# A change to a kernel

A Trainium2 kernel in Tile for eight cores. Each change is traced through the code before it is run; then its result is given, and at the end why.

## The inputs

From the reference program:

~~~python
D_MODEL = 2048
BATCH = 1
SEQ = 256
DEPTH = 1
CHUNK = 64
M_WIDTH = D_MODEL // 2
R_WIDTH = D_MODEL - M_WIDTH
M_HEADS = 4
M_HEAD_DIM = M_WIDTH // M_HEADS
R_BLOCKS = 8
R_BLOCK_DIM = R_WIDTH // R_BLOCKS
CONV_WIDTH = 4
LRU_C = 8.0
N_GROUPS = 4
EXPERTS_PER_GROUP = 8
N_EXPERTS = N_GROUPS * EXPERTS_PER_GROUP
TOP_K = 2
D_EXPERT = D_MODEL // 4
MOE_BLOCK = 128
EPS = 1e-6
IN_SPLITS = [M_WIDTH, M_WIDTH, M_WIDTH, M_WIDTH, M_HEADS, M_HEADS, R_WIDTH, R_WIDTH]
IN_WIDTH = sum(IN_SPLITS)
kernel_name = 'hybrid_mlstm_rglru_hmoe_block'
_first_inputs = setup_float32
_narrow_inputs = setup_float32
~~~

The reference program's inputs, by name, type and shape, before any split over the cores:

~~~text
x: bfloat16 [1, 256, 2048]
c: bfloat16 [1, 2048]
w_ada: bfloat16 [1, 2048, 12288]
b_ada: bfloat16 [1, 12288]
w_in: bfloat16 [1, 2048, 6152]
b_gates: bfloat16 [1, 8]
conv_qk: bfloat16 [1, 4, 2048]
mh_norm_g: bfloat16 [1, 1024]
lru_conv_w: bfloat16 [1, 4, 1024]
lru_conv_b: bfloat16 [1, 1024]
w_lru_a: bfloat16 [1, 8, 128, 128]
b_lru_a: bfloat16 [1, 1024]
w_lru_x: bfloat16 [1, 8, 128, 128]
b_lru_x: bfloat16 [1, 1024]
lru_lambda: bfloat16 [1, 1024]
lru_norm_g: bfloat16 [1, 1024]
w_out: bfloat16 [1, 2048, 2048]
w_group: bfloat16 [1, 2048, 4]
b_group: bfloat16 [1, 4]
w_router: bfloat16 [1, 2048, 32]
b_router: bfloat16 [1, 32]
w_e_gate: bfloat16 [1, 32, 2048, 512]
w_e_up: bfloat16 [1, 32, 2048, 512]
w_e_down: bfloat16 [1, 32, 512, 2048]
final_g: bfloat16 [2048]
~~~

## The kernel

This version passes the check below. Parts that the changes do not touch are left out, as marked.

~~~python
import numpy as np
from contextlib import ExitStack
from concourse import bass, mybir
BF = mybir.dt.bfloat16
F32 = mybir.dt.float32
I32 = mybir.dt.int32
OP = mybir.AluOpType
AF = mybir.ActivationFunctionType
AX = mybir.AxisListType
A4 = ("core_a", "core_b")
A8 = ("core_a", "core_b", "hbm")
ALL = [list(range(8))]
EPS = 1e-6
LN64 = 4.1588830833596715
def input_shard_spec():
    return {
        "mh_norm_g": (None, A4),
        "lru_conv_w": (None, None, A4),
        "lru_conv_b": (None, A4),
        "b_lru_a": (None, A4),
        "b_lru_x": (None, A4),
        "lru_lambda": (None, A4),
# ... lines 23 to 30 left out
def kernel(tc, ins, outs):
    nc = tc.nc
    V, S, G, T, Y = nc.vector, nc.scalar, nc.gpsimd, nc.tensor, nc.sync
    NU = 5
    NF = 12
# ... lines 36 to 47 left out
    pid = nc.partition_id()
    h4 = pid // 2
    par = pid % 2
    with tc.sbuf_pool(name="cst", bufs=1) as cst, tc.sbuf_pool(name="wring", bufs=11) as wring, \
            tc.sbuf_pool(name="big", bufs=3) as big, tc.sbuf_pool(name="sm", bufs=2) as sm, \
            tc.psum_pool(name="pa", bufs=4) as pa, tc.psum_pool(name="pb", bufs=4) as pb:
        def bank(pool=pb):
            return pool.tile([128, 512], F32, name="bank")
        def wtile():
            return wring.tile([128, 4096], BF, name="w")
        def bigt(dt=BF):
            return big.tile([128, 4096], BF, name="bigt")
        ag1 = cst.tile([128, 8, 4], F32, name="ag1")
        agh = cst.tile([128, 8, 42], F32, name="agh")
        yall = cst.tile([128, 8, 2, 256], BF, name="yall")
        x1all = cst.tile([128, 8, 2, 256], BF, name="x1all")
        lgall = cst.tile([128, 8, 2, 37], F32, name="lgall")
        rs = yall
        fin = x1all
        fss = cst.tile([128, 8, 2], F32, name="fss")
        stream = []
        def dep(inst, other, sync=False):
            tc.add_manual_dep(inst.ins, other.ins.name, mybir.DependencyInfo(mybir.DependencyClass.Sync if sync else mybir.DependencyClass.NoSync, mybir.DependencyReason.DATA), reason="order")
        def bulk1(out, in_, **kw):
            d = Y.dma_start(out=out, in_=in_, **kw)
            if len(stream) >= 4:
                dep(d, stream[-4], True)
            stream.append(d)
        def bulk(out, in_, split, n=4, **kw):
            for q in range(n):
                if split == 1 and out.shape[1] == 2 and n == 4:
                    o, i = out[:, q // 2, (q % 2) * 1024:(q % 2 + 1) * 1024], in_[:, q // 2, (q % 2) * 1024:(q % 2 + 1) * 1024]
                else:
                    w = out.shape[1] // n
                    o, i = out[:, q * w:(q + 1) * w], in_[:, q * w:(q + 1) * w]
                bulk1(o, i, **kw)
        def table(name, after):
            p = S.preload_act_table_set(name)
            if after is not None:
                dep(p, after)
            return p
        cT = cst.tile([128, 16], BF, name="cT")
        Y.dma_start(out=cT[:], in_=ins["c"][0].rearrange("(p a) -> p a", a=16))
        brow2 = cst.tile([2, 256], BF, name="brow2")
        prow = cst.tile([14, 256], BF, name="prow")
        cq = ins["conv_qk"][0].rearrange("j (g c) -> j g c", g=2)
        Y.dma_start(out=prow[0:4, :], in_=cq[:, 0, bass.ds(h4 * 256, 256)])
        x_sb = big.tile([128, 2, 2048], BF, name="bigt")
        xv = ins["x"][0].rearrange("(t p) c -> p t c", p=128)
        Y.dma_start(out=x_sb[:, 0], in_=xv[:, 0])
        Y.dma_start(out=x_sb[:, 1], in_=xv[:, 1])
        idf = cst.tile([128, 128], F32, name="idf")
        G.memset(idf[:], 0.0)
        G.affine_select(out=idf[:], in_=idf[:], compare_op=OP.not_equal, fill=1.0, base=0, pattern=[[-1, 128]], channel_multiplier=1)
        brow = cst.tile([6, 256], BF, name="brow")
        G.dma_start(out=brow[:], in_=ins["b_ada"][0].rearrange("(s r c) -> s r c", s=6, r=8)[:, bass.ds(pid, 1), :].rearrange("s r c -> s (r c)"))
        G.dma_start(out=brow2[:], in_=ins["b_ada"][0].rearrange("(s h r c) -> s h r c", s=6, h=4, r=2)[5, bass.ds(h4, 1)].rearrange("h r c -> (h r) c"))
        G.dma_start(out=prow[4:8, :], in_=cq[:, 1, bass.ds(h4 * 256, 256)])
        for i, n in enumerate(["mh_norm_g", "lru_conv_b", "b_lru_a", "b_lru_x", "lru_lambda", "lru_norm_g"]):
            G.dma_start(out=prow[8 + i:9 + i, :], in_=ins[n][:])
        G.dma_start(out=prow[0:4, :], in_=ins["lru_conv_w"][0], cond=par > 0)
        wav = ins["w_ada"][0].rearrange("(p a) (s r c) -> p a s r c", p=128, s=6, r=8)
        wada = {}
        def load_ada(s):
            t = wtile()
            v = t[:].rearrange("p (a c) -> p a c", c=256)
            bulk(v, wav[:, :, s, bass.ds(pid, 1), :].rearrange("p a r c -> p a (r c)"), 8)
            wada[s] = v
        load_ada(1)
        load_ada(0)
        wr = cst.tile([128, 2, 36], BF, name="wr")
        bg = cst.tile([1, 8], BF, name="bg")
        brt = cst.tile([1, 36], BF, name="brt")
        fgb = cst.tile([128, 256], BF, name="fgb")
        wlr = cst.tile([128, 2, 2, 128], BF, name="wlr")
        oh = cst.tile([128, 192], F32, name="oh")
        xsh = cst.tile([128, 2, 256], BF, name="xsh")
        wiv = ins["w_in"][0].rearrange("(a p) c -> p a c", p=128)
        c0 = par * 4104
        def load_in(c, cond=None, n=4):
            t = wtile()
            v = t[:].rearrange("p (a c) -> p a c", c=256)
            kw = dict(n=n) if cond is None else dict(cond=cond, n=n)
            bulk(v, wiv[:, :, bass.ds(c, 256)], 8, **kw)
            return v
        evn = par < 1
        wA = load_in(h4 * 256 + c0)
        wB = load_in(h4 * 256 + c0 + 1024)
        wg = cst.tile([128, 16, 8], BF, name="wg")
        Y.dma_start(out=wg[:], in_=wiv[:, :, 4096:4104])
        G.dma_start(out=oh[:], in_=sel_tab[bass.ds(pid, 1), :].rearrange("o c -> (o c)").partition_broadcast(128))
        G.dma_start(out=bg[:], in_=ins["b_gates"][:])
        Y.dma_start(out=wlr[:, 0], in_=ins["w_lru_a"][0].rearrange("n c d -> c n d"), cond=par > 0)
        Y.dma_start(out=wlr[:, 1], in_=ins["w_lru_x"][0].rearrange("n c d -> c n d"), cond=par > 0)
        wC = load_in(h4 * 256 + 2048, evn, 2)
        wD = load_in(h4 * 256 + 3072, evn, 2)
        for q, w in enumerate((wC, wD)):
            bulk(w, wav[:, :, 5, bass.ds(h4 * 2 + q, 1), :].rearrange("p a r c -> p a (r c)"), 8, n=1, cond=par > 0)
        Y.dma_start(out=xsh[:], in_=xv[:, :, bass.ds(pid * 256, 256)])
        G.dma_start(out=wr[:, :, 0:4], in_=ins["w_group"][0].rearrange("(i p) c -> p i c", p=128))
        G.dma_start(out=wr[:, :, 4:36], in_=ins["w_router"][0].rearrange("(i p) c -> p i c", p=128))
        G.dma_start(out=brt[:, 0:4], in_=ins["b_group"][:])
        G.dma_start(out=brt[:, 4:36], in_=ins["b_router"][:])
        load_ada(3)
        load_ada(4)
        load_ada(2)
        wo_t = wtile()
        wo = wo_t[:].rearrange("p (a c) -> p a c", c=256)
        bulk(wo, ins["w_out"][0].rearrange("(a p) c -> p a c", p=128), 8)
        Y.dma_start(out=fgb[:], in_=ins["final_g"][:].partition_broadcast(128))
        def load_whole(e, cond=None):
            kw = {} if cond is None else dict(cond=cond)
            tl = []
            for k, n_ in enumerate(("w_e_gate", "w_e_up", "w_e_down")):
                src = ins[n_][0][bass.ds(e, 1)].rearrange("r a b -> (r a) b").rearrange("(a p) f -> p a f", p=128)
                n = 8 if k < 2 else 2
                for q in range(2):
                    t = wtile()
                    v = t[:].rearrange("p (a f) -> p a f", a=n)
                    bulk(v, src[:, q * n:(q + 1) * n, :], n // 2, **kw)
                    tl.append(v)
            return tl
        def load_half(e, cond=None, pieces=4):
            kw = dict(n=pieces) if cond is None else dict(cond=cond, n=pieces)
            tl = []
            for k, n_ in enumerate(("w_e_gate", "w_e_up", "w_e_down")):
                src = ins[n_][0][bass.ds(e, 1)].rearrange("r a b -> (r a) b")
                t = wtile()
                if k < 2:
                    v = t[:].rearrange("p (a f) -> p a f", f=256)
                    bulk(v, src.rearrange("(a p) f -> p a f", p=128)[:, :, bass.ds(par * 256, 256)], 8, **kw)
                else:
                    v = t[:].rearrange("p (a f) -> p a f", f=2048)
                    bulk(v, src.rearrange("(h a p) f -> p h a f", p=128, a=2)[:, bass.ds(par, 1)].rearrange("p h a f -> p (h a) f"), 1, **kw)
                tl.append(v)
            return tl
        wex0 = load_whole(pid)
        wex1 = load_half(h4 + 8)
        idb = cst.tile([128, 128], BF, name="idb")
        V.tensor_copy(idb[:], idf[:])
        onef = cst.tile([128, 128], F32, name="onef")
        V.memset(onef[:], 1.0)
        zrow = cst.tile([1, 128], BF, name="zrow")
        V.memset(zrow[:], 0.0)
        oneb = cst.tile([128, 256], BF, name="oneb")
        V.memset(oneb[:], 1.0)
        e6 = cst.tile([6, 6, 2], BF, name="e6")
        V.memset(e6[:], 0.0)
        V.tensor_copy(e6[:, :, 0], idf[0:6, 0:6])
        upf = cst.tile([128, 128], F32, name="upf")
        G.affine_select(out=upf[:], in_=onef[:], compare_op=OP.is_ge, fill=0.0, base=0, pattern=[[1, 128]], channel_multiplier=-1)
        sub = cst.tile([128, 128], BF, name="sub")
        G.affine_select(out=sub[:], in_=oneb[:, 0:128], compare_op=OP.is_gt, fill=0.0, base=0, pattern=[[1, 128]], channel_multiplier=-1)
        neg = cst.tile([128, 128], F32, name="neg")
        V.tensor_scalar(neg[:], upf[:], -1e30, 1e30, OP.mult, OP.add)
        iot = cst.tile([128, 256], BF, name="iot")
        G.iota(iot[:], pattern=[[1, 256]], base=1, channel_multiplier=0, allow_small_or_imprecise_dtypes=True)
        epst = cst.tile([128, 3], F32, name="epst")
# ... lines 206 to 209 left out
        def rsq(out, ssum, scale, tb=None):
            i = S.activation(out, ssum, AF.Ln, bias=eps, scale=scale)
            if tb is not None:
                dep(i, tb)
            return S.activation(out, out, AF.Exp, scale=-0.5)
        with tc.collective(replica_groups=ALL, sems=11, shared_outs=[ag1[:], agh[:], yall[:], x1all[:], lgall[:], fss[:]]) as cc:
            ct = sm.tile([128, 16], F32, name="ct")
# ... lines 217 to 220 left out
            cs = sm.tile([128, 16], F32, name="cs")
            V.tensor_tensor(cs[:], ct[:], cT[:], OP.mult)
            chl = cst.tile([128, 16, 2], BF, name="chl")
            V.tensor_copy(chl[:, :, 0], cs[:])
            V.tensor_tensor(chl[:, :, 1], cs[:], chl[:, :, 0], OP.subtract)
            mod = cst.tile([128, 6, 2], F32, name="mod")
            def adaln(segs, after=None):
                p = bank()
                pv = p[:, 0:24].rearrange("p (s i k) -> p s i k", s=6, i=2)
                for s in segs:
                    for i in range(2):
                        m = T.matmul(pv[:, s, i, :], brow[:, i * 128:(i + 1) * 128], e6[:, s, :], start=True, stop=False)
                        if after is not None:
                            dep(m, after)
                        for a in range(16):
                            after_ = T.matmul(pv[:, s, i, :], wada[s][:, a, i * 128:(i + 1) * 128], chl[:, a, :], start=False, stop=(a == 15))
                lo, hi = min(segs), max(segs) + 1
                V.tensor_reduce(mod[:, lo:hi, :].rearrange("p s i -> p (s i)"), pv[:, lo:hi].rearrange("p s i k -> p (s i) k"), AX.X, OP.add)
                return after_
            ss = cst.tile([128, 3], F32, name="ss")
            rst = cst.tile([128, 2], F32, name="rst")
            sq = big.tile([128, 2, 2048], BF, name="bigt")
# ... lines 243 to 253 left out
            for g in range(4):
                pt = bank(pa)
                pv = pt[:].bitcast(BF).rearrange("p (a t c) -> p a t c", a=4, t=2)
                for k in range(4):
                    for t in range(2):
                        i = T.transpose(pv[:, k, t, :], xn[:, t, (4 * g + k) * 128:(4 * g + k + 1) * 128], idb[:])
                        if lastT is not None:
                            dep(i, lastT)
                        lastT = i
                if g % 2 == 0:
                    V.tensor_copy(xT_t[:, g * 1024:(g + 1) * 1024], pt[:].bitcast(BF))
                elif g == 1:
                    S.copy(xT_t[:, g * 1024:(g + 1) * 1024], pt[:].bitcast(BF))
                else:
                    V.tensor_copy(xT_t[:, 3072:3584], pt[:].bitcast(BF)[:, 0:512])
                    S.copy(xT_t[:, 3584:4096], pt[:].bitcast(BF)[:, 512:1024])
                if g == 1:
                    lastT = adaln([0], lastT)
            my1 = cst.tile([128, 4], F32, name="my1")
# ... lines 273 to 277 left out
            pc = cst.tile([128, 2, 14], F32, name="pc")
# ... lines 279 to 289 left out
            dg = mx.tile([128, 2, 2, 4, 128], BF, name="dg")
# ... lines 291 to 294 left out
            rawA = mx.tile([128, 2, 259], BF, name="rawA")
            rawB = mx.tile([128, 2, 259], BF, name="rawB")
# ... lines 297 to 307 left out
            ls = cst.tile([128, 2], F32, name="ls")
            lab = sm.tile([128, 2], F32, name="lab")
# ... lines 310 to 328 left out
            def conv(k, raw, p, after=None):
                for i in range(2):
                    for j in range(4):
                        m = T.matmul(p[:, i * 256:(i + 1) * 256], dg[:, k, i, j, :], raw[:, i, j:j + 256], start=(j == 0), stop=(j == 3))
                        if after is not None:
                            dep(m, after)
                            after = None
                return m
# ... lines 337 to 344 left out
            ysend = cst.tile([128, 2, 256], BF, name="ysend")
            payh = cst.tile([128, 42], F32, name="payh")
            G.memset(payh[:], 0.0)
            gm = mx.tile([128, 2, 2, 4], F32, name="gm")
            V.tensor_tensor(gm[:].rearrange("p t k c -> p (t k) c"), gp[:, 0:16].rearrange("p (t c) -> p t c", c=4),
                            oh[:, 32:36].unsqueeze(1).broadcast_to([128, 4, 4]), OP.mult)
            gif = mx.tile([128, 2, 2], F32, name="gif")
            V.tensor_reduce(gif[:].rearrange("p t k -> p (t k)"), gm[:].rearrange("p t k c -> p (t k) c"), AX.X, OP.add)
            ig, fg = gif[:, :, 0], gif[:, :, 1]
            lf = mx.tile([128, 2], F32, name="lf")
            ab = mx.tile([128, 2], F32, name="ab")
# ... lines 356 to 361 left out
            lfb = mx.tile([128, 2, 128], F32, name="lfb")
# ... lines 363 to 365 left out
            def cums(after):
                dep(T.matmul(fp[:, 0:1], upf[:], lf[:, 0:1], start=True, stop=True), after)
                T.matmul(fp[:, 1:2], onef[:], lf[:, 0:1], start=True, stop=False)
                T.matmul(fp[:, 1:2], upf[:], lf[:, 1:2], start=False, stop=True)
                T.matmul(fp[:, 256:384], lfb[:, 0], upf[:], start=True, stop=True)
                T.matmul(fp[:, 384:512], lfb[:, 0], onef[:], start=True, stop=False)
                return T.matmul(fp[:, 384:512], lfb[:, 1], upf[:], start=False, stop=True)
            m = inproj(wB, rawB, m, cums)
            xr = mx.tile([128, 2, 256], F32, name="xr")
            xrb = mx.tile([128, 2, 256], BF, name="xrb")
# ... lines 376 to 378 left out
            ac = mx.tile([128, 2], F32, name="ac")
            V.tensor_tensor(ac[:], ig, fp[:, 0:2], OP.subtract)
            acb = mx.tile([128, 2], F32, name="acb")
            V.tensor_scalar(acb[:], ac[:], -LN64, None, OP.add)
            dgA = mx.tile([128, 2, 128], F32, name="dgA")
            for t in range(2):
                V.tensor_scalar(dgA[:, t], idf[:], ac[:, t:t + 1], None, OP.mult)
            wrf = cst.tile([128, 2, 36], F32, name="wrf")
            G.tensor_copy(wrf[:], wr[:])
            b8 = cst.tile([1, 36], F32, name="b8")
            G.tensor_scalar(b8[:], brt[:], 0.125, None, OP.mult)
            with tc.If(evn) as cnd:
# ... lines 391 to 393 left out
                zer = mx.tile([128, 256], F32, name="zer")
                V.memset(zer[:], 0.0)
                M = mx.tile([128, 256], F32, name="M")
                V.tensor_tensor_scan(M[:], ap[:, 0:256], zer[:], 0.0, OP.max, OP.max)
                X = mx.tile([128, 3, 128], F32, name="X")
# ... lines 399 to 401 left out
                E = mx.tile([128, 3, 128], F32, name="E")
                dep(S.activation(E[:, 0:2], X[:, 0:2], AF.Exp, bias=acb[:, 0:1], scale=-1.0), tb)
                S.activation(E[:, 2], X[:, 2], AF.Exp, bias=acb[:, 1:2], scale=-1.0)
                emb = mx.tile([128, 256], F32, name="emb")
# ... lines 406 to 410 left out
                for k, p in enumerate((cvA, cvB)):
                    th = mx.tile([128, 512], F32, name=f"th{k}")
                    lastk = S.activation(th[:], p[:], AF.Tanh, scale=0.5)
                    dep(lastk, tb)
                    qt = mx.tile([128, 2, 256], BF, name=f"qk{k}")
# ... lines 416 to 418 left out
                va = mx.tile([128, 2, 256], BF, name="va")
# ... lines 420 to 433 left out
                P = mx.tile([128, 3, 128], BF, name="P")
                V.tensor_tensor(P[:].rearrange("p a c -> p (a c)"), sp[:, 0:384], E[:].rearrange("p a c -> p (a c)"), OP.mult)
                og = mx.tile([128, 2, 256], F32, name="og")
                gh = mx.tile([128, 2], F32, name="gh")
                V.tensor_scalar(gh[:], pc[:, :, 8], 0.5, None, OP.mult)
                def oproj(i, lo, hi, p, after):
                    for a in range(lo, hi):
                        m = T.matmul(p[:, 0:256], wD[:, a, i * 128:(i + 1) * 128], hnT[:, a], start=(a == 0), stop=(a == 15))
                        if after is not None:
                            dep(m, after)
                            after = None
                    return m
# ... lines 446 to 451 left out
                den = mx.tile([128, 256], F32, name="den")
                d2 = mx.tile([128, 256], BF, name="d2")
# ... lines 454 to 459 left out
                nsq = mx.tile([128, 2, 256], BF, name="nsq")
# ... lines 461 to 474 left out
                ng = mx.tile([128, 2, 256], F32, name="nog")
# ... lines 476 to 488 left out
            with cnd.Else():
                hb = mx.tile([128, 2, 2], F32, name="hb")
# ... lines 491 to 493 left out
                for k in range(2):
                    p = bank()
                    tt = mx.tile([128, 2, 256], F32, name=f"tg{k}")
# ... lines 497 to 511 left out
                aa = mx.tile([128, 2, 256], F32, name="og")
# ... lines 513 to 515 left out
                ge = mx.tile([128, 2, 256], F32, name="th0")
                gq = mx.tile([128, 2, 256], F32, name="th1")
                V.scalar_tensor_tensor(gq[:], gr, 0.044715, gr, OP.mult, OP.mult)
                V.scalar_tensor_tensor(gq[:], gq[:], 1.0, gr, OP.add, OP.mult)
                tl_ = mx.tile([128, 2, 256], F32, name="tl")
# ... lines 521 to 537 left out
                ysq = mx.tile([128, 2, 256], BF, name="nsq")
                sp = bank()
                rr = mx.tile([128, 2, 256], F32, name="nog")
# ... lines 541 to 551 left out
            lt = lts.enter_context(tc.sbuf_pool(name="lt", bufs=2, reuse_waits="tile"))
            inc = cc.remote_dma_broadcast_einops(yall[:], ysend[:], remote_sem=cc.sems[1], repeat="R p i c -> S p R i c")
            lastT = adaln([3])
            shb = lt.tile([128, 2, 128], F32, name="shb2", bufs=1)
# ... lines 556 to 565 left out
            sc2 = cst.tile([128, 2], F32, name="sc2")
            V.tensor_scalar(sc2[:], mod[:, 4, :], 1.0, None, OP.add)
            wsc = cst.tile([128, 2, 36], F32, name="wsc")
# ... lines 569 to 571 left out
            xshT = cst.tile([128, 2, 256], F32, name="xshT")
# ... lines 573 to 585 left out
            x1T = cst.tile([128, 2, 256], F32, name="x1T")
            x1b = cst.tile([128, 2, 256], BF, name="x1b")
            sqT = lt.tile([128, 2, 256], F32, name="sqT", bufs=1)
            xsT = lt.tile([128, 2, 256], BF, name="xsT", bufs=1)
            pay = cst.tile([128, 2, 37], F32, name="pay")
# ... lines 591 to 630 left out
            rot = [0]
            def nxt():
                rot[0] += 1
                return P8[5 + rot[0] % 3]
            cc.wait_inc(cc.sems[2], inch, acquire=[agh[:]])
            lb = lt.tile([128, 36], F32, name="lb", bufs=1)
            V.tensor_reduce(lb[:], agh[:, :, 2:38].rearrange("p r c -> p c r"), AX.X, OP.add)
            cc.wait_inc(cc.sems[4], incl, acquire=[lgall[:]])
            lg = lt.tile([128, 2, 37], F32, name="lg", bufs=1)
            V.tensor_reduce(lg[:].rearrange("p t c -> p (t c)"), lgall[:].rearrange("p r t c -> p (t c) r"), AX.X, OP.add)
            r2 = cst.tile([128, 2], F32, name="r2")
            rsq(r2[:], lg[:, :, 36], 1.0 / 2048, tbr)
            L = lt.tile([128, 2, 36], F32, name="L", bufs=1)
            lgb = lt.tile([128, 2], BF, name="lgb", bufs=1)
# ... lines 645 to 650 left out
            gx = lt.tile([128, 2], F32, name="gx", bufs=1)
            V.tensor_reduce(gx[:], L[:, :, 0:4], AX.X, OP.max)
            ge = lt.tile([128, 2, 4], F32, name="gexp", bufs=1)
            V.tensor_tensor(ge[:], L[:, :, 0:4], gx[:].unsqueeze(2).broadcast_to([128, 2, 4]), OP.subtract)
            pen = lt.tile([128, 2, 4], F32, name="pen", bufs=1)
            V.tensor_scalar(pen[:], ge[:], 0.0, -1e30, OP.is_lt, OP.mult)
            S.activation(ge[:], ge[:], AF.Exp)
            Lm = lt.tile([128, 2, 4, 8], F32, name="Lm", bufs=1)
            for t in range(2):
                V.tensor_tensor(Lm[:, t], L[:, t, 4:36].rearrange("p (g e) -> p g e", g=4), pen[:, t].unsqueeze(2).broadcast_to([128, 4, 8]), OP.add)
            m8 = lt.tile([128, 2, 8], F32, name="m8", bufs=1)
            for t in range(2):
                V.max(m8[:, t], Lm[:, t].rearrange("p g e -> p (g e)"))
            sel = lt.tile([128, 2, 32], F32, name="sel", bufs=1)
            selb = lt.tile([128, 2, 32], BF, name="selb", bufs=1)
            for t in range(2):
                V.tensor_scalar(sel[:, t], Lm[:, t].rearrange("p g e -> p (g e)"), m8[:, t, 1:2], None, OP.is_ge)
            V.tensor_copy(selb[:], sel[:])
            pp = nxt()
            T.matmul(pp[:, 0:32], sub[:], selb[:, 0], start=True, stop=True)
            T.matmul(pp[:, 32:64], oneb[:, 0:128], selb[:, 0], start=True, stop=False)
            T.matmul(pp[:, 32:64], sub[:], selb[:, 1], start=False, stop=True)
            T.matmul(pp[:, 64:96], oneb[:, 0:128], selb[:, 0], start=True, stop=False)
            T.matmul(pp[:, 64:96], oneb[:, 0:128], selb[:, 1], start=False, stop=True)
            wm = nxt()
            for _ in range(7):
                T.matmul(wm[0:64, 0:256], selb[:].rearrange("p t e -> p (t e)"), iot[:], start=True, stop=True)
            psel = lt.tile([128, 2, 32], F32, name="psel", bufs=1)
            V.scalar_tensor_tensor(psel[:].rearrange("p t e -> p (t e)"), pp[:, 0:64], 1.0, sel[:].rearrange("p t e -> p (t e)"), OP.add, OP.mult)
            ps_ = lt.tile([128, 2, 6], F32, name="ps_", bufs=1)
            ws = lt.tile([128, 2, 6], F32, name="ws", bufs=1)
            t8 = lt.tile([128, 2, 8], F32, name="t8", bufs=1)
            oh8 = oh[:, 0:8].unsqueeze(1).broadcast_to([128, 2, 8])
            V.tensor_tensor(t8[:], psel[:, :, 0:8], oh8, OP.mult)
            V.tensor_reduce(ps_[:, :, 0:1], t8[:], AX.X, OP.add)
            Sel = lt.tile([128, 6, 2, 128], BF, name="Sel", bufs=1)
            Wsl = lt.tile([128, 6, 2, 128], BF, name="Wsl", bufs=1)
            def select(j, after=None):
                for t in range(2):
                    i = V.tensor_scalar(Sel[:, j, t], iot[:, 0:128], ps_[:, t, j:j + 1], r2[:, t:t + 1], OP.is_equal, OP.mult)
                    if after is not None:
                        dep(i, after)
                return i
            lsel = select(0)
            t32 = lt.tile([128, 2, 32], F32, name="t32", bufs=1)
            oh32 = oh[:, 140:172].unsqueeze(1).broadcast_to([128, 2, 32])
            cnt = lt.tile([128, 32], F32, name="cnt", bufs=1)
            dep(V.tensor_copy(cnt[:], pp[:, 64:96]), lsel)
            fi = lt.tile([1, 16], F32, name="fi", bufs=1)
            tk = lt.tile([1, 2, 32], F32, name="tk", bufs=1)
            G.memset(fi[:], 0.0)
            ohF = [oh[:, 0:32], oh[:, 140:172]]
            for j in range(2):
                V.tensor_tensor(tk[:, j], cnt[0:1], ohF[j][0:1], OP.mult)
            V.tensor_reduce(fi[:, 0:2], tk[:], AX.X, OP.add)
            V.tensor_scalar(fi[:, 0:2], fi[:, 0:2], 64.0, 128.0, OP.max, OP.min)
            ci0 = cst.tile([1, 2], I32, name="ci0")
            lci0 = V.tensor_copy(ci0[:], fi[:, 0:2])
            big_ = lt.tile([128, 32], F32, name="big_", bufs=1)
            i = V.tensor_scalar(big_[:], cnt[:], 128.0, None, OP.is_gt)
            dep(i, lci0)
            ne = lt.tile([128, 32], F32, name="ne", bufs=1)
            V.scalar_tensor_tensor(ne[:], cnt[:], 0.0, oh[:, 76:108], OP.is_gt, OP.mult)
            V.tensor_tensor(ne[:], ne[:], big_[:], OP.add)
            cum = lt.tile([128, 32], F32, name="cum", bufs=1)
            V.tensor_tensor_scan(cum[:], onef[:, 0:32], ne[:], 0.0, OP.mult, OP.add)
            beg = lt.tile([128, 32], F32, name="beg", bufs=1)
            V.tensor_tensor(beg[:], cum[:], ne[:], OP.subtract)
            qq = lt.tile([128, NU], F32, name="qq", bufs=1)
            V.scalar_tensor_tensor(qq[:], oh[:, 172:177], cum[:, 31:32], oh[:, 180:185], OP.mult, OP.add)
            V.scalar_tensor_tensor(qq[:], qq[:], 0.0, oh[:, 36:41], OP.is_gt, OP.mult)
            q1 = qq[:].unsqueeze(2).broadcast_to([128, NU, 32])
            def perU(a, p=128):
                return a.unsqueeze(1).broadcast_to([p, NU, 32])
            U = lt.tile([128, NU, 32], F32, name="U", bufs=1)
            kk = lt.tile([128, NU, 32], F32, name="kk", bufs=1)
            V.tensor_tensor(U[:], perU(cum[:]), q1, OP.is_ge)
            V.tensor_tensor(kk[:], q1, perU(beg[:]), OP.subtract)
            V.scalar_tensor_tensor(U[:], kk[:], 0.0, U[:], OP.is_gt, OP.mult)
            Uk = U
            U = lt.tile([128, 4, 32], F32, name="U4", bufs=1)
# ... lines 732 to 734 left out
            ci = cst.tile([1, 16], I32, name="ci")
            ti = lt.tile([1, 4, 32], F32, name="ti", bufs=1)
            V.tensor_tensor(ti[:], U[0:1, 0:4], oh[0:1, 44:76].unsqueeze(1).broadcast_to([1, 4, 32]), OP.mult)
            V.tensor_reduce(fi[:, 8:12], ti[:], AX.X, OP.add)
            V.tensor_reduce(fi[:, 12:13], U[0:1, 1], AX.X, OP.add)
            V.tensor_reduce(fi[:, 13:14], U[0:1, 2:4].rearrange("p u e -> p (u e)"), AX.X, OP.add)
            lci = V.tensor_copy(ci[:, 8:16], fi[:, 8:16])
            i = V.tensor_scalar(kk[:], kk[:], 1.0, 128.0, OP.subtract, OP.mult)
            dep(i, lci)
            V.tensor_tensor(kk[:], kk[:], perU(oh[:, 108:140]), OP.add)
            off = lt.tile([128, NU], F32, name="off", bufs=1)
            V.tensor_tensor(kk[:], kk[:], Uk[:], OP.mult)
            V.tensor_reduce(off[:], kk[:], AX.X, OP.add)
            V.tensor_tensor(off[:, 2:3], off[:, 2:3], off[:, 3:4], OP.add)
            V.tensor_copy(off[:, 3:4], off[:, 4:5])
            tj = lt.tile([1, 4, 32], F32, name="tj", bufs=1)
            V.tensor_tensor(tj[:], U[0:1, 0:4], cnt[0:1, :].unsqueeze(1).broadcast_to([1, 4, 32]), OP.mult)
            V.tensor_reduce(fi[:, 2:6], tj[:], AX.X, OP.add)
            V.tensor_tensor(fi[:, 2:6], fi[:, 2:6], off[0:1, 0:4], OP.subtract)
            V.tensor_scalar(fi[:, 2:6], fi[:, 2:6], 64.0, 128.0, OP.max, OP.min)
            ci2 = cst.tile([1, 4], I32, name="ci2")
            lci2 = V.tensor_copy(ci2[:], fi[:, 2:6])
            eid = Y.value_load(ci[0:1, 8:9], min_val=0, max_val=31)
            wexu = [load_whole(eid)]
# ... lines 759 to 766 left out
            nm = lt.tile([128, 2], F32, name="nm", bufs=1)
            V.tensor_scalar(nm[:], m8[:, :, 0], -1.0, None, OP.mult)
            Pe = lt.tile([128, 2, 32], F32, name="Pe", bufs=1)
            es = lt.tile([128, 2], F32, name="es", bufs=1)
            gs = lt.tile([128, 2], F32, name="gs", bufs=1)
            V.tensor_reduce(gs[:], ge[:], AX.X, OP.add)
            for t in range(2):
                lastexp = S.activation(Pe[:, t], Lm[:, t].rearrange("p g e -> p (g e)"), AF.Exp, bias=nm[:, t:t + 1])
                V.scalar_tensor_tensor(Pe[:, t], sel[:, t], 1.0, Pe[:, t], OP.mult, OP.mult, accum_out=es[:, t:t + 1])
            tbs = table("silu_and_others", lastexp)
            V.tensor_tensor(es[:], es[:], gs[:], OP.mult)
            V.reciprocal(es[:], es[:])
            for t in range(2):
                V.tensor_scalar(Pe[:, t], Pe[:, t], es[:, t:t + 1], None, OP.mult)
            cc.wait_inc(cc.sems[3], inc, acquire=[x1all[:]])
            acc = lt.tile([128, 2, 2048], BF, name="acc", bufs=1)
            snd_t = lt.tile([128, 4096], BF, name="snd", bufs=1)
            yl = lt.tile([128, 3, 2048], BF, name="yl", bufs=1)
            pcl = lt.tile([128, 3, 2, 128], BF, name="pcl", bufs=1)
            regs = {}
            def shape_of(j):
                src = ci0[0:1, j:j + 1] if j < 2 else ci2[0:1, j - 2:j - 1]
                cv = T.value_load(src, min_val=64, max_val=128)
                rg = T.shape_register(3 + j % 2)
                regs[j] = (rg, T.move_shape([rg], [[(1, cv)]]))
            def dmm(j, o, l, rr_, **kw):
                if j < 0:
                    return T.matmul(o, l, rr_, **kw)
                rg, mv = regs[j]
                m = T.matmul(o.shape_from_register(rg), l, rr_.shape_from_register(rg), **kw)
                tc.add_manual_dep(m.ins, mv.ins.name, mybir.DependencyInfo(mybir.DependencyClass.NoSync, mybir.DependencyReason.DATA), reason="shape")
                return m
            def evict(o, p, c):
                if c % 2:
                    return V.tensor_copy(o, p[:])
                return S.copy(o, p[:])
            def gather(j):
                xg_t = bigt()
                xg = xg_t[:, 0:2048].rearrange("p (a c) -> p a c", c=128)
                for g in range(4):
                    p = P8[(0, 1, 2, 4)[g]]
                    for k in range(4):
                        a = 4 * g + k
                        for t in range(2):
                            dmm(j or -1, p[:, k * 128:(k + 1) * 128], x1all[:, a // 2, t, a % 2 * 128:(a % 2 + 1) * 128], Sel[:, j, t, :], start=(t == 0), stop=(t == 1))
                    if g == 1 and j == 0:
                        shape_of(0)
                        shape_of(1)
                    bias = agh[:, 2 * g:2 * g + 2, 0:2]
                    if g % 2 == 0:
                        last = V.tensor_tensor(xg[:, 4 * g:4 * g + 4].rearrange("p (r i) c -> p r i c", i=2), p[:].rearrange("p (r i c) -> p r i c", i=2, c=128),
                                               bias.unsqueeze(3).broadcast_to([128, 2, 2, 128]), OP.add)
                    else:
                        for k in range(4):
                            S.activation(xg[:, 4 * g + k], p[:, k * 128:(k + 1) * 128], AF.Identity, bias=agh[:, 2 * g + k // 2, k % 2:k % 2 + 1])
                return xg, last
            def slotT(j, out):
                pt = nxt()
                for t in range(2):
                    T.transpose(pt[:].bitcast(BF)[:, t * 128:(t + 1) * 128], Wsl[:, j, t, :], idb[:])
                V.tensor_copy(out.rearrange("p t c -> p (t c)"), pt[:].bitcast(BF)[:, 0:256])
            def addacc():
                for c in range(4):
                    for t in range(2):
                        p = nxt()
                        for b in range(2):
                            T.matmul(p[:], pcl[:, b, t, :], yl[:, b, c * 512:(c + 1) * 512], start=(b == 0), stop=(b == 1))
                        evict(acc[:, t, c * 512:(c + 1) * 512], p, t)
                G.memset(pcl[:, 0:2], 0.0)
            def expert(j, wg_, nh, wd):
                xg, last = gather(j)
                if j == 2:
                    addacc()
                hh = lt.tile([128, 4, 128], BF, name="hh")
                for k in range(2):
                    p = P8[3 + k]
                    T.matmul(p[:, 0:nh * 128], zrow[:], zrow[:].unsqueeze(1).broadcast_to([1, nh, 128]), start=True, stop=False)
                    for a in range(16):
                        for ht in range(nh):
                            dmm(j, p[:, ht * 128:(ht + 1) * 128], wg_(k, a)[:, ht * 128:(ht + 1) * 128], xg[:, a, :], start=False, stop=(a == 15 and ht == nh - 1))
                    if k == 0:
                        si = lt.tile([128, 512], F32, name="si", bufs=1)
                        dep(S.activation(si[:, 0:nh * 128], p[:, 0:nh * 128], AF.Silu), tbs)
                    else:
                        for q in range(nh // 2):
                            last = V.tensor_tensor(hh[:, 2 * q:2 * q + 2].rearrange("p h c -> p (h c)"), si[:, q * 256:(q + 1) * 256], p[:, q * 256:(q + 1) * 256], OP.mult)
                for n in {0: (1,), 1: (2,), 2: (3, 4, 5)}.get(j, ()):
                    select(n, last)
                    wsel(n)
                b = j % 2 if j < 4 else 2
                slotT(j, pcl[:, b])
                ps4 = P8[5:8] + P8[0:1]
                for ht in range(nh):
                    for c in range(4):
                        T.matmul(ps4[c][:], hh[:, ht, :], wd(ht)[:, c * 512:(c + 1) * 512], start=(ht == 0), stop=(ht == nh - 1))
                for c in range(4):
                    evict(yl[:, b, c * 512:(c + 1) * 512], ps4[c], c)
                return last
            V.tensor_tensor(t32[:], psel[:], oh32, OP.mult)
            V.tensor_reduce(ps_[:, :, 1:2], t32[:], AX.X, OP.add)
            V.tensor_tensor(t8[:], Pe[:, :, 0:8], oh8, OP.mult)
            V.tensor_reduce(ws[:, :, 0:1], t8[:], AX.X, OP.add)
            V.tensor_tensor(t32[:], Pe[:], oh32, OP.mult)
            V.tensor_reduce(ws[:, :, 1:2], t32[:], AX.X, OP.add)
            def wsel(j):
                for t in range(2):
                    V.tensor_scalar(Wsl[:, j, t], iot[:, 0:128], ps_[:, t, j:j + 1], ws[:, t, j:j + 1], OP.is_equal, OP.mult)
            wsel(0)
            nw = nc.values_load(ci[0:1, 12:13], min_val=0, max_val=1)
            nh_ = nc.values_load(ci[0:1, 13:14], min_val=0, max_val=2)
            last = expert(0, lambda k, a: wex0[2 * k + a // 8][:, a % 8], 4, lambda ht: wex0[4 + ht // 2][:, ht % 2])
            for t in range(2):
                tm = lt.tile([128, 4, 32], F32, name="tm", bufs=2)
                i = V.tensor_tensor(tm[:], U[:], psel[:, t].unsqueeze(1).broadcast_to([128, 4, 32]), OP.mult)
                dep(i, lci2)
                dep(i, last)
                V.tensor_reduce(ps_[:, t, 2:6], tm[:], AX.X, OP.add)
                V.tensor_tensor(ps_[:, t, 2:6], ps_[:, t, 2:6], off[:, 0:4], OP.subtract)
            for t in range(2):
                tw = lt.tile([128, 4, 32], F32, name="tm", bufs=2)
                V.tensor_tensor(tw[:], U[:], Pe[:, t].unsqueeze(1).broadcast_to([128, 4, 32]), OP.mult)
                V.tensor_reduce(ws[:, t, 2:6], tw[:], AX.X, OP.add)
            expert(1, lambda k, a: wex1[k][:, a], 2, lambda ht: wex1[2][:, ht])
            def whole(u):
                wu = wexu[u]
                shape_of(u + 2)
                expert(u + 2, lambda k, a: wu[2 * k + a // 8][:, a % 8], 4, lambda ht: wu[4 + ht // 2][:, ht % 2])
            def half(u):
                wu = wexh[u]
                shape_of(u + 4)
                expert(u + 4, lambda k, a: wu[k][:, a], 2, lambda ht: wu[2][:, ht])
            whole(0)
            with tc.If(nw > 0):
                whole(1)
            def addhalf():
                for c in range(4):
                    for t in range(2):
                        p = nxt()
                        o = acc[:, t, c * 512:(c + 1) * 512]
                        T.matmul(p[:], pcl[:, 2, t, :], yl[:, 2, c * 512:(c + 1) * 512], start=True, stop=True)
                        V.tensor_tensor(o, o, p[:], OP.add)
            def final(nb):
                for t in range(2):
                    ps4 = P8[1:5] if t == 0 else P8[5:8] + P8[0:1]
                    for c in range(4):
                        p = ps4[c]
                        a_ = acc[:, t, c * 512:(c + 1) * 512]
                        o = snd_t[:, t * 2048 + c * 512:t * 2048 + (c + 1) * 512]
                        if c % 2 == 0:
                            T.matmul(p[:], idb[:], a_, start=True, stop=False)
                        for b in range(nb):
                            T.matmul(p[:], pcl[:, b, t, :], yl[:, b, c * 512:(c + 1) * 512], start=(c % 2 == 1 and b == 0), stop=(b == nb - 1))
                        if c % 2:
                            V.tensor_tensor(o, p[:], a_, OP.add)
                        else:
                            S.copy(o, p[:])
            with tc.If(nh_ < 1) as cnd:
                final(2)
            with cnd.Else():
                half(0)
                with tc.If(nh_ > 1):
                    addhalf()
                    half(1)
                final(3)
            incr = []
            for t in range(2):
                incr.append(cc.remote_dma_broadcast_einops(rs[:, :, t, :], snd_t[:, t * 2048:(t + 1) * 2048], remote_sem=cc.sems[5 + t], rearrange="R p (S c) -> S p R c"))
            x1 = lt.tile([128, 2, 256], F32, name="x1", bufs=1)
            g2b = lt.tile([128, 256], F32, name="g2b", bufs=1)
            g2c = cst.tile([128, 2], F32, name="g2c")
            V.tensor_copy(g2c[:], agh[:, bass.ds(h4 * 2 + 1, 1), bass.ds(par * 2 + 38, 2)].rearrange("p o c -> p (o c)"))
            p = nxt()
            for t in range(2):
                for i in range(2):
                    T.transpose(p[:, (t * 2 + i) * 128:(t * 2 + i + 1) * 128], x1T[:, i, t * 128:(t + 1) * 128], idf[:])
            V.tensor_copy(x1[:].rearrange("p t c -> p (t c)"), p[:])
            p = nxt()
            for i in range(2):
                dgt = lt.tile([128, 128], F32, name="shb")
# ... lines 946 to 948 left out
            zb = cst.tile([128, 2, 256], BF, name="zb")
            zs = cst.tile([128, 2], F32, name="zs")
            ob = big.tile([128, 2, 2048], BF, name="bigt")
            ov = outs[0][0].rearrange("(t p) c -> p t c", p=128)
            incs = []
            for t in range(2):
                cc.wait_inc(cc.sems[5 + t], incr[t], acquire=[rs[:, :, t, :]])
                p = nxt()
                for r in range(8):
                    T.matmul(p[:, 0:256], idb[:], rs[:, r, t, :], start=(r == 0), stop=(r == 7))
                z = lt.tile([128, 256], F32, name="z")
                V.tensor_tensor(z[:], p[:, 0:256], g2b[:], OP.mult)
                V.tensor_tensor(z[:], z[:], x1[:, t], OP.add)
                dmp = lt.tile([128, 256], BF, name="dmp", bufs=1)
# ... lines 963 to 968 left out
            for t in range(2):
                inc, inc2 = incs[t]
                cc.wait_inc(cc.sems[9 + t], inc2, acquire=[fss[:, :, t:t + 1]])
                fs = lt.tile([128, 1], F32, name="fs")
                V.tensor_reduce(fs[:], fss[:, :, t], AX.X, OP.add)
                fr = lt.tile([128, 1], F32, name="fr")
                rsq(fr[:], fs[:], 1.0 / 2048, tbf)
# ... lines 976 to 982 left out
~~~

## The check

Each version is built for the chip and then run in the instruction-level simulator with its race detector on. The run must end, and the outputs must be finite and agree with the reference within bounds. A version can fail by a data race, a semaphore race, a deadlock, NaN or inf, wrong values, a read of memory that it has not written, or a refusal by the build. The simulator fills memory that was never written with NaN and refuses most reads of bytes that still belong to an earlier tile. Tile gives a tile its slot at its first write; tiles of one tag take their slots in the order in which the code first writes them, while other ready work may be reordered; a deadlock over slots is found when the kernel is built. The race detector takes semaphore waits and drains, with what follows from them, as order. Queue order serves between TensorE's matmuls and transposes, except in the row-tile case below; on another engine it does not order a compute instruction's write after an earlier compute instruction's read, whatever the distance. It also counts as data races, when nothing orders them, two engines on one PSUM bank and 32-partition quadrant, reads included; two matmuls from different row tiles of one tiling mode into one bank and quadrant; and two Pool instructions in which different Q7 cores both read or both write the same 16 partitions, the cores being counted from each operand's start partition. A wait on an engine's compute instruction covers its earlier compute instructions. Most reads of SBUF or PSUM bytes last written under another tensor's name are refused, padding included.

## Change 1, to the kernel above

~~~diff
--- before.py
+++ after.py
@@ -141,14 +141,14 @@
         Y.dma_start(out=wlr[:, 1], in_=ins["w_lru_x"][0].rearrange("n c d -> c n d"), cond=par > 0)
         wC = load_in(h4 * 256 + 2048, evn, 2)
         wD = load_in(h4 * 256 + 3072, evn, 2)
-        for q, w in enumerate((wC, wD)):
-            bulk(w, wav[:, :, 5, bass.ds(h4 * 2 + q, 1), :].rearrange("p a r c -> p a (r c)"), 8, n=1, cond=par > 0)
         Y.dma_start(out=xsh[:], in_=xv[:, :, bass.ds(pid * 256, 256)])
         G.dma_start(out=wr[:, :, 0:4], in_=ins["w_group"][0].rearrange("(i p) c -> p i c", p=128))
         G.dma_start(out=wr[:, :, 4:36], in_=ins["w_router"][0].rearrange("(i p) c -> p i c", p=128))
         G.dma_start(out=brt[:, 0:4], in_=ins["b_group"][:])
         G.dma_start(out=brt[:, 4:36], in_=ins["b_router"][:])
         load_ada(3)
+        for q, w in enumerate((wC, wD)):
+            bulk(w, wav[:, :, 5, bass.ds(h4 * 2 + q, 1), :].rearrange("p a r c -> p a (r c)"), 8, n=1, cond=par > 0)
         load_ada(4)
         load_ada(2)
         wo_t = wtile()
@@ -781,8 +781,8 @@
             cc.wait_inc(cc.sems[3], inc, acquire=[x1all[:]])
             acc = lt.tile([128, 2, 2048], BF, name="acc", bufs=1)
             snd_t = lt.tile([128, 4096], BF, name="snd", bufs=1)
-            yl = lt.tile([128, 3, 2048], BF, name="yl", bufs=1)
-            pcl = lt.tile([128, 3, 2, 128], BF, name="pcl", bufs=1)
+            yl = lt.tile([128, 2, 2048], BF, name="yl", bufs=1)
+            pcl = lt.tile([128, 2, 2, 128], BF, name="pcl", bufs=1)
             regs = {}
             def shape_of(j):
                 src = ci0[0:1, j:j + 1] if j < 2 else ci2[0:1, j - 2:j - 1]
@@ -804,7 +804,7 @@
                 xg_t = bigt()
                 xg = xg_t[:, 0:2048].rearrange("p (a c) -> p a c", c=128)
                 for g in range(4):
-                    p = P8[(0, 1, 2, 4)[g]]
+                    p = P8[g]
                     for k in range(4):
                         a = 4 * g + k
                         for t in range(2):
@@ -832,11 +832,26 @@
                         for b in range(2):
                             T.matmul(p[:], pcl[:, b, t, :], yl[:, b, c * 512:(c + 1) * 512], start=(b == 0), stop=(b == 1))
                         evict(acc[:, t, c * 512:(c + 1) * 512], p, t)
-                G.memset(pcl[:, 0:2], 0.0)
+            def fold(b):
+                for c in range(4):
+                    for t in range(2):
+                        p = nxt()
+                        o = acc[:, t, c * 512:(c + 1) * 512]
+                        if t:
+                            T.matmul(p[:], idb[:], o, start=True, stop=False)
+                        T.matmul(p[:], pcl[:, b, t, :], yl[:, b, c * 512:(c + 1) * 512], start=not t, stop=True)
+                        if t:
+                            S.copy(o, p[:])
+                        else:
+                            V.tensor_tensor(o, o, p[:], OP.add)
             def expert(j, wg_, nh, wd):
-                xg, last = gather(j)
+                if j >= 3:
+                    xgs[j] = gather(j)
+                xg, last = xgs[j]
                 if j == 2:
                     addacc()
+                if j == 3:
+                    fold(0)
                 hh = lt.tile([128, 4, 128], BF, name="hh")
                 for k in range(2):
                     p = P8[3 + k]
@@ -850,15 +865,24 @@
                     else:
                         for q in range(nh // 2):
                             last = V.tensor_tensor(hh[:, 2 * q:2 * q + 2].rearrange("p h c -> p (h c)"), si[:, q * 256:(q + 1) * 256], p[:, q * 256:(q + 1) * 256], OP.mult)
-                for n in {0: (1,), 1: (2,), 2: (3, 4, 5)}.get(j, ()):
-                    select(n, last)
-                    wsel(n)
-                b = j % 2 if j < 4 else 2
+                if j == 1:
+                    shape_of(2)
+                if j < 2:
+                    xgs[j + 1] = gather(j + 1)
+                b = (0, 1, 0, 0, 1, 1)[j]
                 slotT(j, pcl[:, b])
-                ps4 = P8[5:8] + P8[0:1]
+                ps4 = P8[5:8] + P8[4:5]
                 for ht in range(nh):
                     for c in range(4):
                         T.matmul(ps4[c][:], hh[:, ht, :], wd(ht)[:, c * 512:(c + 1) * 512], start=(ht == 0), stop=(ht == nh - 1))
+                if j == 0:
+                    wsel(1)
+                    select(2, last)
+                elif j < 3:
+                    for n in {1: (2, 3), 2: (4, 5)}[j]:
+                        wsel(n)
+                        if n > 2:
+                            select(n, last)
                 for c in range(4):
                     evict(yl[:, b, c * 512:(c + 1) * 512], ps4[c], c)
                 return last
@@ -874,6 +898,8 @@
             wsel(0)
             nw = nc.values_load(ci[0:1, 12:13], min_val=0, max_val=1)
             nh_ = nc.values_load(ci[0:1, 13:14], min_val=0, max_val=2)
+            xgs = {0: gather(0)}
+            select(1, xgs[0][1])
             last = expert(0, lambda k, a: wex0[2 * k + a // 8][:, a % 8], 4, lambda ht: wex0[4 + ht // 2][:, ht % 2])
             for t in range(2):
                 tm = lt.tile([128, 4, 32], F32, name="tm", bufs=2)
@@ -889,7 +915,8 @@
             expert(1, lambda k, a: wex1[k][:, a], 2, lambda ht: wex1[2][:, ht])
             def whole(u):
                 wu = wexu[u]
-                shape_of(u + 2)
+                if u:
+                    shape_of(u + 2)
                 expert(u + 2, lambda k, a: wu[2 * k + a // 8][:, a % 8], 4, lambda ht: wu[4 + ht // 2][:, ht % 2])
             def half(u):
                 wu = wexh[u]
@@ -898,16 +925,9 @@
             whole(0)
             with tc.If(nw > 0):
                 whole(1)
-            def addhalf():
-                for c in range(4):
-                    for t in range(2):
-                        p = nxt()
-                        o = acc[:, t, c * 512:(c + 1) * 512]
-                        T.matmul(p[:], pcl[:, 2, t, :], yl[:, 2, c * 512:(c + 1) * 512], start=True, stop=True)
-                        V.tensor_tensor(o, o, p[:], OP.add)
             def final(nb):
                 for t in range(2):
-                    ps4 = P8[1:5] if t == 0 else P8[5:8] + P8[0:1]
+                    ps4 = P8[0:4] if t == 0 else P8[5:8] + P8[4:5]
                     for c in range(4):
                         p = ps4[c]
                         a_ = acc[:, t, c * 512:(c + 1) * 512]
@@ -921,13 +941,13 @@
                         else:
                             S.copy(o, p[:])
             with tc.If(nh_ < 1) as cnd:
-                final(2)
+                final(1)
             with cnd.Else():
                 half(0)
                 with tc.If(nh_ > 1):
-                    addhalf()
+                    fold(1)
                     half(1)
-                final(3)
+                final(2)
             incr = []
             for t in range(2):
                 incr.append(cc.remote_dma_broadcast_einops(rs[:, :, t, :], snd_t[:, t * 2048:(t + 1) * 2048], remote_sem=cc.sems[5 + t], rearrange="R p (S c) -> S p R c"))
~~~

### Trace

1. The diff, in order.
 - Load order: the odd-core `w_ada` segment-5 loads into `wC` and `wD` move after `load_ada(3)`. Tag `w`, DMA list `stream`.
 - `yl` and `pcl` shrink from three slots to two.
 - `gather` uses banks `P8[0..3]` instead of 0, 1, 2, 4.
 - `addacc` loses the `pcl` memset; a new `fold(b)` adds slot `b` to `acc`.
 - `expert` takes `xg` from `xgs`. It gathers j+1 early for j < 2, calls `shape_of(2)` at j = 1, gets a new slot table and down banks 5, 6, 7, 4, and reorders `select`/`wsel`.
 - `gather(0)` and `select(1, ...)` precede `expert(0)`.
 - `whole` skips `shape_of(2)`; `addhalf` goes; `final` uses banks 0–3 and 5, 6, 7, 4, with counts 1 and 2.

2. Does moving the conditional loads change slot order? First writes of tag `w` run ada1, ada0, wA, wB, wC, wD, ada3, ada4, ada2, wo, then `wex0`. `wC` and `wD` are first written by their `load_in` calls, which stay put, so the order is unchanged. `wC` and `wD` are first written by `load_in`, so the moved writes need no new slot. `bulk1` makes each DMA wait on `stream[-4]`, always an earlier one, so no cycle forms. The two conditions, `par < 1` and `par > 0`, are exclusive, and Tile orders the two writers of one tile. Closed.

3. Does the two-slot table keep every contribution? `b = (0, 1, 0, 0, 1, 1)[j]`.
 - j = 0 and j = 1 fill slots 0 and 1. `addacc` at j = 2 copies both into `acc` before j = 2 refills slot 0.
 - If `nw` is 1, j = 3 calls `fold(0)`, which adds j = 2, and then refills slot 0. If `nw` is 0, slot 0 keeps j = 2.
 - With `nh_` 0, `final(1)` adds slot 0. With 1, j = 4 fills slot 1 and `final(2)` adds both. With 2, `fold(1)` saves j = 4, j = 5 refills slot 1, and `final(2)` adds both.
 Every expert counts once. The removed memset gave `pcl` slots zero for cases where they would be read stale; here slot 1 is read after j = 2 only when j = 4 has refilled it.

4. Is `fold` legal? For t = 1 it issues `idb` × `o` with `start=True, stop=False`, then `pcl` × `yl` with `start=False`, and `S.copy(o, p[:])` writes bf16 SBUF from PSUM. For t = 0, one matmul with `start=True`, then a VectorE add with a single PSUM input. The Trainium skill's PSUM page allows VectorE one tensor input from PSUM, and this one has one. Each `nxt()` bank is opened by its own start. Closed.

5. Do the new banks leave unwritten columns? For j > 0, `dmm` writes only the register's column count, while the eviction reads all 512 columns. `gather(0)` passes `j or -1`, which is −1, so it writes `P8[0..3]` in full first; later leftovers are finite, and the expert matmuls use only the register's columns. The gate tile also sits in `P8[3]`; the early `gather(1)` writes it after the Silu read in code order, and Tile tracks that bank. Down tiles in `P8[4]` follow the VectorE product that reads the up result. Closed.

6. Are shape registers set before use? `gather(0)` calls `shape_of(0)` and `shape_of(1)` at g = 1 and needs neither itself. `gather(1)`, inside `expert(0)`, finds `regs[1]`. `shape_of(2)` at j = 1 rewrites register 3, whose j = 0 matmuls come earlier in the code; j = 1 uses register 4. `ci2` is filled well before. `shape_of(3)` and later stay in `whole` and `half`, ahead of their gathers. In the printed order the values are right.

7. Who writes `ps_` before each `select`? `select(j)` reads `ps_[:, t, j:j + 1]` as a per-partition scalar.
 - Column 0: `V.tensor_reduce(ps_[:, :, 0:1], t8[:], AX.X, OP.add)`, early.
 - Column 1: `V.tensor_reduce(ps_[:, :, 1:2], t32[:], AX.X, OP.add)`, before `wsel(0)`.
 - Columns 2 to 5: `V.tensor_reduce(ps_[:, t, 2:6], tm[:], AX.X, OP.add)` and the subtraction of `off`, both in the loop after `last = expert(0, ...)`.
 `select(1, xgs[0][1])` reads column 1, already written.

8. Now `expert(0)` by hand. It takes `xgs[0]`, makes gate, up and `hh`, calls `gather(1)`, `slotT(0, ...)` and the down matmuls, then meets `if j == 0: wsel(1); select(2, last)`. For t = 0, `select(2)` issues `V.tensor_scalar(Sel[:, 2, 0], iot[:, 0:128], ps_[:, 0, 2:3], r2[:, 0:1], ...)`, and for t = 1 the same with `ps_[:, 1, 2:3]`. The loop that writes column 2 is emitted only after `expert(0)` returns: its first line carries `dep(i, last)` with the `last` that `expert(0)` returned. The old code called `select(2)` in `expert(1)`, after that loop; the new one is a whole expert too early.

9. Could something else supply column 2? `ps_` is `lt.tile([128, 2, 6], F32, ...)`, and no printed line memsets it; every printed writer is listed in step 7. The omitted lines 759 to 766 stand beside the `wexu` set-up; the printed lines give them no part in this column. Could Tile swap the two? Dependencies follow code order: the later `tensor_reduce` is a write after this read and must wait for it, so the read stays first on every schedule.

10. What does the read find? `lt` opens late, after many `mx` tiles, so the bytes either hold an earlier tile's data, which the simulator refuses, or its NaN fill. In the NaN case, if the read is let through, `is_equal` would give no matching slot and `Sel[:, 2]` would be wrong. No second `select(2)` follows: j = 1 calls only `select(3)` and j = 2 calls `select(4)` and `select(5)`. If the read is let through, `gather(2)` would then use the bad selection, and the result would be finite but wrong.

11. Do the other moved selections hold? `wsel(1)` reads `ws` column 1, written before `wsel(0)`. At j = 1, `wsel(2)`, `wsel(3)` and `select(3)` follow the loops that write `ws` and `ps_` columns 2 to 5; j = 2 is later still. Only `select(2)` is early.

12. Forecast. The slots, banks and weight loads stand. The certain fault is `select(2, last)` in `expert(0)` reading `ps_[:, t, 2:3]` before its only printed writers. It is met first as a read of bytes never written or still another tile's; wrong values are the fallback if the read is let through.

Verdict before the run: it reads memory that it has not written, or goes out of bounds (chance of passing: 3 in 100).

### Result

The version read memory that it had not written, or went out of bounds.

~~~text
concourse.bass_interp.WorkerFailure: Worker process crashed during simulation: 1 (exit code 1), 2 (exit code 1), 3 (exit code 1), 4 (exit code 1), 5 (exit code 1), 6 (exit code 1), 7 (exit code 1), 8 (exit code 1)
Worker 1 raised RuntimeError: Attempt to read data for sbuf tensor ps__1249 (id: 133) accessed memory that's potentially conflicting with
- rawB_464 (line 296, id: 67)
(The other workers' errors are in this exception's `raised`, and on stderr.)
~~~

## Trying a fix

Step 8 found this fault. On worker 1 the refused tile `ps__1249` (id 133) is the `ps_` that `select(2, last)` reads inside `expert(0)`, and `rawB_464` (line 296, id 67) is the earlier tile of step 10 whose bytes column 2 still holds.

~~~diff
--- before.py
+++ after.py
@@ -878,5 +878,4 @@
                 if j == 0:
                     wsel(1)
-                    select(2, last)
                 elif j < 3:
                     for n in {1: (2, 3), 2: (4, 5)}[j]:
@@ -913,4 +912,5 @@
                 V.tensor_tensor(tw[:], U[:], Pe[:, t].unsqueeze(1).broadcast_to([128, 4, 32]), OP.mult)
                 V.tensor_reduce(ws[:, t, 2:6], tw[:], AX.X, OP.add)
+            select(2, last)
             expert(1, lambda k, a: wex1[k][:, a], 2, lambda ht: wex1[2][:, ht])
             def whole(u):
~~~

`select(2, last)` now follows both writes of `ps_[:, t, 2:6]` and still precedes `gather(2)` inside `expert(1)`. Its `last` is the product in `expert(0)`, an earlier instruction, so no cycle forms, and no tile or bank is added. The remaining risk is a fault that the first read hid: the early gathers, the rewrite of shape register 3, the two slots or `fold`. By the printed lines these hold, so a pass is likely. Chance of passing: 83 in 100.

The patched version passed the check.

The pass confirms that `select(2, last)` was the fault and that no other one stopped the check. The patch cures it: both column writers now precede the read, which still precedes `gather(2)`. It gives up the place of `select(2)` ahead of the `expert(0)` evictions. The two loops could instead be emitted before the call inside `expert(0)`. The lines that make the list `P8` are left out, so that its entries are distinct banks is not shown by the printed lines on which the forecast rested. The patched version was not run on a chip.

## Why change 1 failed

The deciding rule, that bytes still belonging to an earlier tile may not be read, comes from the check and its message. Before change 1, `select(2)` ran inside `expert(1)`, after the loop, which protected it. A chip would be harmed too, by the code: `is_equal` would compare against leftover bytes, `Sel[:, 2]` would be wrong, and `gather(2)` uses it with no later `select(2)` (not run).

The trace in hindsight. The forecast of the trace was right. Step 8 decided it, by setting `select(2, last)` in `expert(0)` against the loop emitted after it; step 7 supplied the column writers and step 9 the fixed order. Step 9 leaned on left-out lines ("beside the `wexu` set-up"); the result settles that doubt, since nothing unseen had written the bytes read. For worker 1, the only one whose message is printed, it also settles step 10's choice between another tile's bytes and NaN fill, in favour of the former. The wrong-values fallback stays not run. The patched version keeps the moved loads, two-slot table, new banks and register order of steps 2 to 6, so the check accepts them; this shows nothing about a chip.

To carry over. When a change hoists a call that reads part of a shared tile, list the writers of that part and confirm that they are emitted before the new place, including writers left in the caller after the function returns.
